# A change to a kernel

A Trainium2 kernel in raw Bass. Each change is traced through the code before it is run; then its result is given, and at the end why.

## The inputs

From the reference program:

~~~python
D_MODEL = 1024
BATCH = 1
SEQ = 256
DEPTH = 2
GRID_W = 64
N_Q_HEADS = 8
N_KV_HEADS = 2
HEAD_DIM = 64
Q_BLOCK = 128
ROPE_THETA = 10000.0
ATTN_WIDTH = N_Q_HEADS * HEAD_DIM
KV_WIDTH = N_KV_HEADS * HEAD_DIM
SGU_GROUPS = 8
SGU_WIDTH = 512
SGU_GROUP_DIM = SGU_WIDTH // SGU_GROUPS
SGU_CHUNK = 128
Q_END = ATTN_WIDTH
K_END = Q_END + KV_WIDTH
V_END = K_END + KV_WIDTH
Z_END = V_END + 2 * SGU_WIDTH
GA_END = Z_END + D_MODEL
IN_COLS = GA_END + D_MODEL
N_EXPERTS = 64
TOP_K = 8
N_GROUPS = 8
TOPK_GROUPS = 4
EXPERT_FF = 256
SHARED_FF = 256
ROUTED_SCALE = 2.5
MOE_BLOCK = 128
ALPHA = (2 * DEPTH) ** 0.25
BETA = (8 * DEPTH) ** -0.25
D_A = D_MODEL // 2
HEAD_A = 64
N_HEADS_A = D_A // HEAD_A
LORA_DECAY = 64
LORA_ICLR = 64
LORA_GATE = 128
N_DIR = 2
C_RWKV = 3 * D_A + N_DIR * LORA_DECAY + N_DIR * LORA_ICLR + LORA_GATE
RWKV_SPLITS = [D_A, 2 * D_A, 3 * D_A, 3 * D_A + N_DIR * LORA_DECAY,
               3 * D_A + N_DIR * LORA_DECAY + N_DIR * LORA_ICLR]
def setup_inputs(seed=0):
    out = dict(first_inputs(seed))
    for name, value in second_inputs(seed + 1).items():
        if name != "x":
            out[name + "_2"] = value
    return out
def setup_inputs(seed=0):
    import zlib
    import numpy as np
    out = dict(_drawn_inputs(seed))
    spreads = {}
    factors = {'q_scale': 8.0,
     'k_scale': 8.0,
     'sgu_ln_g': 7.632,
     'sgu_ln_b': 8.0,
     'b_spatial': 8.0,
     'norm_ffn1_2': 3.84,
     'k_k_2': 27.564,
     'ln_x_g_2': 24.168,
     'ln_x_b_2': 20.463,
     'q_gain_2': 5.321,
     'k_gain_2': 5.486,
     'subln_g_2': 14.353,
     'norm_ffn2_2': 5.274}
    for name, (base, spread) in spreads.items():
        noise = np.random.default_rng([zlib.crc32(name.encode()), seed]).standard_normal(out[name].shape)
        drawn = base * np.exp(spread * noise) if base else spread * noise
        out[name] = __import__('jax').numpy.asarray(drawn.astype(out[name].dtype))
    for name, factor in factors.items():
        out[name] = (out[name] * factor).astype(out[name].dtype)
    return out
~~~

## The kernel

This version passes the check below. Parts that the changes do not touch are left out, as marked.

~~~python
import math
from contextlib import ExitStack
import numpy as np
import concourse.bass as bass
from concourse import mybir
from concourse.alu_op_type import AluOpType as ALU
ACT = mybir.ActivationFunctionType
F32 = mybir.dt.float32
F32R = mybir.dt.float32r
AX = mybir.AxisListType.X
P = 128
D = 1024
S = 256
DT = D // P
MT = S // P
DEPTH = 2
BANK = 512
# ... lines 18 to 26 left out
E, TOPK, NG, PG, KEEP_G = 64, 8, 8, 8, 4
OCT = 8
FF = 256
# ... lines 30 to 43 left out
CH = 64
# ... lines 45 to 47 left out
CAP = 64
STATIC = E // 2
SPILL = S * TOPK // (CAP + 1)
SPILL_COLS = 32
PAIRS = STATIC + SPILL_COLS // 2
TURN_COLS = E + SPILL_COLS
A_SLOTS, A_W = 4, 4096
B_SLOTS, B_W = 4, 2048
# ... lines 56 to 68 left out
    def take(self, key, bank):
        assert key not in self.uses, key
        self.uses[key] = (bank, self.count[bank])
        self.count[bank] += 1
    def claim(self, pe, key):
        b, n = self.uses[key]
        assert self.claims[b] == n, key
        self.claims[b] += 1
        if n:
            pe.wait_ge(self.freed[b], n)
        return self.t[b]
    def fill(self, ins, key):
        ins.then_inc(self.filled[self.uses[key][0]], 1)
    def read(self, eng, key):
        b, n = self.uses[key]
        eng.wait_ge(self.filled[b], n + 1)
        return self.t[b]
    def free(self, ins, key):
        ins.then_inc(self.freed[self.uses[key][0]], 1)
    def evacuated(self, eng, key):
        b, n = self.uses[key]
        eng.wait_ge(self.freed[b], n + 1)
# ... lines 91 to 100 left out
class Splits:
# ... lines 102 to 108 left out
    def part(self, name, arena, at, lo, n):
        view = arena[:, lo:lo + n]
        self.twin(view, name, at + 4 * lo)
        return view
# ... lines 113 to 124 left out
    def value(self, ap):
        return self(ap).bitcast(F32)
def first_block(nc, a, x_tok, consts):
    with ExitStack() as ctx:
        def sb(name, shape):
            return ctx.enter_context(nc.sbuf_tensor("f_" + name, shape, F32))
        parts_of = Splits(nc, ctx, "f_")
        def sem(name):
            return ctx.enter_context(nc.semaphore("f_" + name))
        ident, cosr, sinr, jlt = consts["ident"], consts["cos"], consts["sin"], consts["jlt"]
# ... lines 135 to 137 left out
        ARENA = 16384
        arena_at = nc.sbuf_base
        arena = sb("arena", [P, ARENA])
        chosen = ctx.enter_context(nc.sbuf_tensor("f_chosen", [P, SPILL_COLS], mybir.dt.int32))
        lnp = sb("lnp", [P, 2, D])
        gate_b = sb("gate_b", [P, D])
        silu_g = sb("silu_g", [P, 2, BANK])
        hid = parts_of.buffer("hid", [P, 2, BANK])
# ... lines 146 to 159 left out
        def part(n):
            at[0] += n
            assert at[0] <= ARENA, at
            return arena[:, at[0] - n:at[0]]
        tmp = part(2560)
        p_tok = part(MT * TOKC).rearrange("p (m c) -> p m c", m=MT)
        gates = part(2 * DT * S).rearrange("p (t s) -> p t s", s=S)
        turned = part(2304)
        qT = part(4 * S).rearrange("p (t s) -> p t s", s=S)
        kT = part(KVH * S).rearrange("p (t s) -> p t s", s=S)
        wsT = part(SG * P).rearrange("p (g i) -> p g i", g=SG)
        oaT = part(4 * S).rearrange("p (t s) -> p t s", s=S)
        obT = wsT.rearrange("p g i -> p (g i)").rearrange("p (t s) -> p t s", s=S)
        qkr = turned[:, 0:MT * QKW].rearrange("p (m c) -> p m c", m=MT)
        kdup = turned[:, MT * QKW:MT * QKW + MT * 4 * HD * 2]
        kdup = kdup.rearrange("p (m c) -> p m c", m=MT)
        yT = turned[:, 0:DT * S].rearrange("p (t s) -> p t s", s=S)
        v_ln = p_tok[:, :, 0:SGU]
        u0, v0 = QKW + KVW, QKW + KVW + SGU
        prob = tmp[:, 0:1024].rearrange("p (b m s) -> p b m s", b=2, m=MT)
        probT = tmp[:, 1024:2048].rearrange("p (b t s) -> p b t s", b=2, t=MT)
# ... lines 181 to 194 stand in the diff
        pwT = arena[0:E, 10240:10240 + 2 * S]
        spill = arena[0:E, 11264:11264 + 4 + 3 * SPILL_COLS]
        iota_cap, iota_spill = consts["moe"][:, 0:CAP], consts["moe"][0:E, 64:96]
        earlier_e, row_of_e = consts["moe"][0:E, 96:160], consts["moe"][0:E, 160:161].broadcast_to([E, P])
        minus_cap, first_row = consts["moe"][0:E, 161:162].broadcast_to([E, P]), consts["moe"][:, 162:163]
        ones_sq, upto = one[:, :].broadcast_to([P, P]), consts["moe"][:, 168:296]
        ws_nat = hid[:, :, :].rearrange("p a b -> p (a b)").rearrange("p (g j) -> p g j", g=SG)
        sums = hid_high
        late_sums, late_part = [lnp[:, h, :].rearrange("p (b c) -> p b c", b=2) for h in range(2)]
        sgu_ln = silu_g
        s_go = sem("layer_cleared")
        names = ["a_slot0", "a_slot1", "a_slot2", "a_slot3", "b_slot0", "b_slot1", "b_slot2",
                 "b_slot3", "early_summed", "late_summed", "early_used", "late_used", "pool_steps", "cond_ready", "mod_ready",
# ... lines 208 to 214 stand in the diff
        cleared = range(min(nums), max(nums) + 1)
        assert len(cleared) == len(nums) and s_go.num not in cleared
        params_landed, ln1_landed, ln2_landed = sem("params_landed"), sem("ln1_landed"), sem("ln2_landed")
        a_landed = [each[f"a_slot{i}"] for i in range(A_SLOTS)]
        b_landed = [each[f"b_slot{i}"] for i in range(B_SLOTS)]
        early_summed, late_summed = each["early_summed"], each["late_summed"]
        early_used, late_used = each["early_used"], each["late_used"]
        pool_steps = each["pool_steps"]
        mod_ready, rotated = each["mod_ready"], each["rotated"]
        vln_ready, gated_ready, max_ready = each["vln_ready"], each["gated_ready"], each["max_ready"]
        prob_ready, merged, var_ready = each["prob_ready"], each["merged"], each["var_ready"]
        std_ready, x_ready, weights_ready = each["std_ready"], each["x_ready"], each["weights_ready"]
        dve_steps, x_high_ready, x_low_ready = each["dve_steps"], each["x_high_ready"], each["x_low_ready"]
# ... lines 228 to 234 stand in the diff
        arrived, cond_ready = each["arrived"], each["cond_ready"]
        rows_landed = each["rows_landed"]
        filled = [each[f"bank_filled{i}"] for i in range(8)]
        freed = [each[f"bank_freed{i}"] for i in range(8)]
        banks = Banks([ctx.enter_context(nc.psum_tensor(f"f_bank{i}", [P, BANK], F32)) for i in range(8)],
                      filled, freed)
# ... lines 241 to 278 left out
        banks.take("router", 2)
        for g in range(2):
            banks.take(("gate2", g), g)
# ... lines 282 to 303 stand in the diff
            return b % 3 == 2
        def statics(slots, first, n):
            return sum(1 for t in range(n % slots, n + 1, slots) if t < first or not spills((t - first) // 2))
# ... lines 307 to 323 left out
        last_use |= {a_wa: ("branch", DT - 1), a_wb: ("branch", DT - 1), a_out: ("out", 0, 1),
                     a_out + 1: ("out", 1, 1), a_shared: ("u", "shared")}
        def slotA(n):
            return ringA[:, n % A_SLOTS, :]
        def slotB(n):
            return ringB[:, n % B_SLOTS, :]
# ... lines 330 to 340 left out
        def leave(eng, l):
            eng.nop().then_inc(arrived, 1)
# ... lines 343 to 346 left out
        def _(sp):
            with sp.Fori(0, DEPTH) as l:
# ... lines 349 to 383 left out
                def gate_up_down(nA, nB, srcs):
                    gu = slotA(nA).rearrange("p (h k c) -> p h k c", h=2, k=DT)
# ... lines 386 to 389 left out
                    sp.dma_start(slotB(nB).rearrange("p (k c) -> p k c", k=2),
                                 srcs[2].rearrange("(k p) c -> p k c", p=P)
                                 ).then_inc(b_landed[nB % B_SLOTS], 16)
# ... lines 393 to 396 left out
                def gate_up(turn, e):
# ... lines 398 to 401 left out
                    for half, name in enumerate(("w_gate", "w_up")):
                        sp.dma_start(slotA(a_exp + turn)[:, half * 2048:(half + 1) * 2048],
                                     a[name][l, e].rearrange("(p k) c -> p (k c)", p=P)
                                     ).then_inc(a_landed[(a_exp + turn) % A_SLOTS], 16)
                def down_rows(turn, e):
                    if turn == B_SLOTS - 1:
                        sp.wait_ge(shared_done, 1)
                    elif turn >= B_SLOTS:
                        banks.read(sp, ("down", (turn - B_SLOTS) // 2, 1))
                    sp.dma_start(slotB(1 + turn), a["w_down"][l, e].rearrange("(p k) c -> p (k c)", p=P)
                                 ).then_inc(b_landed[(1 + turn) % B_SLOTS], 16)
# ... lines 413 to 424 left out
                sp.wait_ge(arrived, 4)
                sp.sem_clear(cleared)
                sp.nop().then_inc(s_go, 1)
        @block.gpsimd
        def _(pool):
            with pool.Fori(0, DEPTH) as l:
# ... lines 431 to 460 left out
                def fetch(dst, name, turn, landed):
                    i = turn - E
# ... lines 463 to 467 left out
                for b in filter(spills, range(PAIRS)):
                    banks.read(pool, ("up", b - 2))
# ... lines 470 to 474 left out
                    banks.read(pool, ("down", b - 2, 1))
                    for j in range(2):
                        n = 1 + 2 * b + j
                        fetch(slotB(n), "w_down", columns(b) + j, spill_b[spill_pairs(b) % 2 * 2 + j])
# ... lines 479 to 481 left out
        def _(pe):
            mm = nc.tensor.matmul
            turn = nc.tensor.transpose
            def landed(n):
                pe.wait_ge(a_landed[n % A_SLOTS], 32 * (n // A_SLOTS + 1))
            def to_features(name, src, n_banks):
                for b in range(n_banks):
                    ps = banks.claim(pe, (name, b))
                    for t in range(2):
                        for m in range(MT):
                            o = t * S + m * P
                            last = turn(ps[:, o:o + P], src[:, m, (2 * b + t) * P:(2 * b + t + 1) * P],
                                        ident[:, :])
                    banks.fill(last, (name, b))
            def gate_rows(name, first):
                for g in range(2):
                    ps = banks.claim(pe, (name, g))
                    for t in range(4):
                        j = first + 4 * g + t
                        last = mm(ps[:, t * P:(t + 1) * P], mod[:, j:j + 1].broadcast_to([P, P]),
                                  ident[:, :], start=True, stop=True)
                    banks.fill(last, (name, g))
            def hidden(ps, w):
                for t in range(2):
                    for k in range(DT):
# ... lines 507 to 528 stand in the diff
                    if spills(b):
                        o = spill_pairs(b)
                        pe.wait_ge(spill_a[o % 2 * 2 + j], l * (32 * n_spilled) + 32 * (o // 2 + 1))
                    else:
                        pe.wait_ge(a_landed[n % A_SLOTS], 32 * statics(A_SLOTS, a_exp, n))
                    gu.append(slotA(n).rearrange("p (h k c) -> p h k c", h=2, k=DT))
# ... lines 535 to 541 stand in the diff
                banks.evacuated(pe, ("hidT", b))
                wd = []
                for j in range(2):
# ... lines 545 to 548 left out
                    else:
                        pe.wait_ge(b_landed[n % B_SLOTS], 16 * statics(B_SLOTS, 1, n))
                    wd.append(slotB(n).rearrange("p (k c) -> p k c", k=2))
                for n in range(2):
                    ps = banks.claim(pe, ("down", b, n))
                    for k in range(2):
                        for j in range(2):
                            last = mm(ps[j * CAP:(j + 1) * CAP, :], hidT[:, k, j * CAP:(j + 1) * CAP],
                                      wd[j][:, k, n * 512:(n + 1) * 512], start=(k == 0), stop=(k == 1))
# ... lines 558 to 573 stand in the diff
            def add_to_tokens(b, n, m):
                if m == 0:
                    banks.evacuated(pe, ("down", b, n))
                    if n == 0:
                        banks.evacuated(pe, ("selT", b))
                for part in (y_high, y_low):
                    last = mm(banks.t[2 * m + n][:, :], parts_of(selT[:, b % 2, m * P:(m + 1) * P]),
                              parts_of(part[:, n, :]), start=False, stop=False, skip_group_check=True)
                return last
            pe.wait_ge(consts["landed"], consts["count"])
            pe.wait_ge(consts["x_landed"], 32)
            with pe.Fori(0, DEPTH) as l:
# ... lines 586 to 588 left out
                banks.fill(turn(ps[:, 0:ROWS], rows[:, :], ident[0:ROWS, 0:ROWS]), "cols")
# ... lines 590 to 719 left out
                for i in range(4):
                    m, half = i // 2, i % 2
                    ps = banks.claim(pe, ("x_tok", i))
                    for q in range(4):
                        last = turn(ps[:, q * P:(q + 1) * P], hT[:, 4 * half + q, m * P:(m + 1) * P], ident[:, :])
# ... lines 725 to 732 left out
                gate_rows("gate2", 5 * DT)
                landed(a_shared)
                shared = slotA(a_shared).rearrange("p (h k c) -> p h k c", h=2, k=DT)
                ps = banks.claim(pe, ("g", "shared"))
                banks.fill(hidden(ps, shared[:, 0]), ("g", "shared"))
# ... lines 738 to 743 left out
                for m in range(MT):
                    last = mm(ps[0:E, 2 * E:2 * E + 1], mask[:, m, :], one[:, :], start=(m == 0), stop=(m == MT - 1))
# ... lines 746 to 751 stand in the diff
                for n, src in enumerate((place_of, weight_of)):
                    for m in range(MT):
                        last = turn(ps[0:E, n * S + m * P:n * S + (m + 1) * P], src[:, m, 0:E], ident[:, :])
                banks.fill(last, "turned")
# ... lines 756 to 811 stand in the diff
        def _(act):
            f = nc.scalar.activation
# ... lines 814 to 816 left out
            def modulate(name, bank, shift, scale):
                ps = banks.read(act, (name, bank))
                for t in range(2):
                    j = 2 * bank + t
                    last = f(hT[:, j, :], ps[:, t * S:(t + 1) * S], ACT.Identity,
                             bias=mod[:, shift + j:shift + j + 1], scale=modp1[:, scale + j:scale + j + 1])
# ... lines 823 to 831 stand in the diff
                f(cond[:, :], cols[:, MODS + SG:ROWS], ACT.Silu).then_inc(cond_ready, 1)
                act.wait_ge(mod_ready, 1)
# ... lines 834 to 852 left out
                for h in range(QH + 1):
                    if 1 <= h <= 4:
                        take_gates(3 + h)
                    if h < QH:
# ... lines 857 to 860 left out
                        for m in range(MT):
                            last = f(prob[:, h % 2, m, :], ps[:, m * S:(m + 1) * S], ACT.Exp,
                                     bias=small[:, 104 + 2 * (h % 2) + m:105 + 2 * (h % 2) + m],
                                     scale=HD ** -0.5,
# ... lines 865 to 879 left out
                for i in range(4):
                    m, half = i // 2, i % 2
                    ps = banks.read(act, ("x_tok", i))
                    f(parts_of(x_high[:, m, :, half * 64:(half + 1) * 64]).rearrange("p k s -> p s k"),
# ... lines 884 to 893 stand in the diff
                        f(silu_t, ps[:, 0:FF], ACT.Silu).then_inc(silu_ready, 1)
# ... lines 895 to 911 stand in the diff
        def _(dve):
            v = nc.vector
# ... lines 914 to 917 left out
            with dve.Fori(0, DEPTH) as l:
                step = Chain(dve, dve_steps)
                def modulate(name, bank, shift, scale):
                    ps = banks.read(dve, (name, bank))
                    for t in range(2):
                        j = 2 * bank + t
                        last = ts(hT[:, j, :], ps[:, t * S:(t + 1) * S], modp1[:, scale + j:scale + j + 1],
                                  mod[:, shift + j:shift + j + 1], ALU.mult, ALU.add)
# ... lines 926 to 939 stand in the diff
                        banks.free(v.tensor_copy(gate_b[:, g * 512:(g + 1) * 512], ps[:, :]), (name, g))
                    for g in range(2):
                        banks.evacuated(dve, (name, g))
                def residual(ps, m, n, done):
                    t = tmp[:, 512 * n:512 * (n + 1)] if done is not None else \
                        silu_g[:, n, :]
# ... lines 946 to 953 left out
                def norm_x(n, landed, done):
# ... lines 955 to 964 left out
                    for m in range(MT):
                        last = ts(x_tok[:, m, :], x_tok[:, m, :], mv[:, m, 0:1], small[:, 64 + m:65 + m],
                                  ALU.subtract, ALU.mult)
# ... lines 968 to 1116 left out
                for i in range(4):
                    m, half = i // 2, i % 2
                    dve.wait_ge(x_high_ready, i + 1)
                    ps = banks.t[banks.uses[("x_tok", i)][0]]
                    high, low = [part[:, m, :, half * 64:(half + 1) * 64] for part in (x_high, x_low)]
                    last = tt(parts_of(low).rearrange("p k s -> p s k"), ps[:, :].rearrange("p (s k) -> p s k", k=DT),
                              parts_of.value(high).rearrange("p k s -> p s k"), ALU.subtract)
                    banks.free(last, ("x_tok", i))
                dve.nop().then_inc(x_low_ready, 4)
# ... lines 1126 to 1158 left out
                dve.nop().then_inc(mask_ready, 1)
# ... lines 1160 to 1162 left out
                v.scalar_tensor_tensor(weight_of[:, :, 0:E], tokens(r(4)), ROUTED_SCALE,
# ... lines 1164 to 1166 left out
                dve.nop().then_inc(places_ready, 1)
                for b in range(2):
                    select(b)
                count = ps[0:E, MT * E:MT * E + 1]
                step(ts(spill[:, 0:1], count, CAP + 0.5, None, ALU.is_gt))
                step(v.scalar_tensor_tensor(spill[:, 1:2], count, 2 * CAP + 0.5, spill[:, 0:1], ALU.is_gt, ALU.add))
                last = v.scalar_tensor_tensor(spill[:, 2:3], count, 3 * CAP + 0.5, spill[:, 1:2], ALU.is_gt, ALU.add)
# ... lines 1174 to 1179 stand in the diff
                banks.evacuated(dve, "before")
                step(ts(since, iota_spill, spill[:, 3:4], None, ALU.subtract))
# ... lines 1182 to 1192 stand in the diff
                                  ps[:, n * 64:(n + 1) * 64].rearrange("p (m e) -> p m e", m=MT))
# ... lines 1194 to 1221 stand in the diff
                    for n in range(2):
                        residual(banks.t[2 * m + n], m, n, None)
                norm_x(4, ln2_landed, 2)
                leave(dve, l)
def second_block(nc, a, x_tok, consts):
    with ExitStack() as ctx:
        def sb(name, shape):
            return ctx.enter_context(nc.sbuf_tensor("s_" + name, shape, F32))
        parts_of = Splits(nc, ctx, "s_")
        def sem(name):
            return ctx.enter_context(nc.semaphore("s_" + name))
        ident = consts["ident"]
# ... lines 1234 to 1243 left out
        ARENA = 29072
        arena_at = nc.sbuf_base
        arena = sb("arena", [P, ARENA])
# ... lines 1247 to 1267 left out
        def view(lo, n, dims=None, **kw):
            assert lo + n <= ARENA, (lo, n)
            ap = arena[:, lo:lo + n]
            return ap.rearrange(dims, **kw) if dims else ap
        ringB = parts_of.part("ringB", arena, arena_at, 0, B_SLOTS * B_W).rearrange("p (b c) -> p b c", b=B_SLOTS)
        silu_g = view(8192, 1024, "p (b c) -> p b c", b=2)
        hid = parts_of.part("hid", arena, arena_at, 9216, 1024).rearrange("p (b c) -> p b c", b=2)
# ... lines 1275 to 1331 left out
        each = {n: sem(n) for n in names}
# ... lines 1333 to 1336 left out
        b_landed = [each[f"b_slot{i}"] for i in range(B_SLOTS)]
# ... lines 1338 to 1348 left out
        merged, dve_steps, arrived = each["merged"], each["dve_steps"], each["arrived"]
# ... lines 1350 to 1352 left out
        banks = Banks([ctx.enter_context(nc.psum_tensor(f"s_bank{i}", [P, BANK], F32)) for i in range(8)],
                      filled, freed)
# ... lines 1355 to 1452 left out
        def slotB(n):
            return ringB[:, n % B_SLOTS, :].rearrange("p (k c) -> p k c", k=2)
# ... lines 1455 to 1457 left out
        def leave(eng, l):
            eng.nop().then_inc(arrived, 1)
            eng.wait_ge(s_go, l + 1)
        @block.sync
        def _(sp):
            with sp.Fori(0, DEPTH) as l:
# ... lines 1464 to 1472 left out
                def load_up(f, s):
# ... lines 1474 to 1476 left out
                    gu = slotA(n).rearrange("p (h k c) -> p h k c", h=2, k=DT)
# ... lines 1478 to 1481 left out
                def load_down(f, s):
# ... lines 1483 to 1485 left out
                    sp.dma_start(slotB(s), w[l, s * FF:(s + 1) * FF, :].rearrange("(k p) c -> p k c", p=P)
                                 ).then_inc(b_landed[s % B_SLOTS], 16)
# ... lines 1488 to 1519 left out
                sp.wait_ge(arrived, 4)
                sp.sem_clear(cleared)
                sp.nop().then_inc(s_go, 1)
# ... lines 1523 to 1545 left out
        def _(pe):
            mm = nc.tensor.matmul
            turn = nc.tensor.transpose
# ... lines 1549 to 1576 left out
            def ffn(f, l):
# ... lines 1578 to 1586 left out
                for s in range(STEPS + 1):
                    if s < STEPS:
                        n = ffn_first[f] + s
                        pe.wait_ge(lowA_ready, (f // 2) * STEPS + s + 1)
                        gu, gu_high = [w.rearrange("p (h k c) -> p h k c", h=2, k=DT)
# ... lines 1592 to 1596 left out
                    if s:
# ... lines 1598 to 1600 left out
                        wd = slotB(r)
# ... lines 1602 to 1875 left out
        def _(act):
# ... lines 1877 to 1882 left out
            def take(key, dst, view_, func=ACT.Copy, **kw):
                banks.free(f(dst, view_(banks.read(act, key)), func, **kw), key)
            def split_up(k, s):
# ... lines 1886 to 1889 left out
                f(parts_of(highA[:, s % 2, :]), slotA(n), ACT.Copy).then_inc(highA_ready, 1)
            def split_down(k, s):
                fills = s // B_SLOTS + 1 + (k // 2) * ((STEPS - 1 - s % B_SLOTS) // B_SLOTS + 1)
                act.wait_ge(b_landed[s % B_SLOTS], 16 * fills)
                if s >= 2:
                    act.wait_ge(down_done, (k // 2) * (STEPS - 1) + s - 1)
                f(parts_of(highB[:, s % 2, :]), ringB[:, s % B_SLOTS, :], ACT.Copy).then_inc(highB_ready, 1)
            def norm(k, at):
# ... lines 1898 to 1908 left out
                for b in range(2):
                    key = ("xT", k, b)
                    ps = banks.read(act, key)
                    for t in range(2):
                        j = 2 * b + t
                        last = f(hT[:, j, :], ps[:, t * S:(t + 1) * S], ACT.Copy, scale=cols[:, at + j:at + j + 1])
                        if k != 1:
                            last = f(parts_of(hT_high[:, j, :]), ps[:, t * S:(t + 1) * S], ACT.Copy,
                                     scale=cols[:, at + j:at + j + 1])
# ... lines 1918 to 1926 left out
            with act.Fori(0, DEPTH) as l:
# ... lines 1928 to 1972 left out
                for d in range(2):
# ... lines 1974 to 1987 left out
                    f(Bt, cs.rearrange("p (t s) -> p t s", s=S), ACT.Exp, scale=DECAY).then_inc(exps_ready, 1)
# ... lines 1989 to 2019 left out
        def _(dve):
# ... lines 2021 to 2027 left out
            with dve.Fori(0, DEPTH) as l:
# ... lines 2029 to 2034 left out
                def variance(out, in_, scale, eps):
                    ts(out, in_, scale, eps, ALU.mult, ALU.add).then_inc(var_ready, 1)
                def norm(k, at):
# ... lines 2038 to 2058 left out
                    if k != 1:
                        for b in range(4):
                            banks.evacuated(dve, ("xT", k, b))
                            two = slice(2 * b, 2 * b + 2)
                            tt(parts_of(hT[:, two, :]), hT[:, two, :], parts_of.value(hT_high[:, two, :]),
                               ALU.subtract).then_inc(hT_split, 1)
                def split_up(k, s):
                    w = slotA(ffn_first[k] + s)
                    dve.wait_ge(highA_ready, (k // 2) * STEPS + s + 1)
                    tt(parts_of(w), w, parts_of.value(highA[:, s % 2, :]), ALU.subtract).then_inc(lowA_ready, 1)
                def split_down(k, s):
                    w = ringB[:, s % B_SLOTS, :]
                    dve.wait_ge(highB_ready, (k // 2) * STEPS + s + 1)
                    tt(parts_of(w), w, parts_of.value(highB[:, s % 2, :]), ALU.subtract).then_inc(lowB_ready, 1)
                def ffn(k):
# ... lines 2074 to 2094 left out
                    dve.nop().then_inc(x_ready, 1)
# ... lines 2096 to 2194 left out
                for d in range(2):
# ... lines 2196 to 2208 left out
                    tt(ce, cs, sw, ALU.subtract).then_inc(cum_ready, 1)
# ... lines 2210 to 2227 left out
                    for duo in range(2):
# ... lines 2229 to 2260 left out
                        for q in range(2):
# ... lines 2262 to 2266 left out
                            dve.nop().then_inc(inv_ready, 1)
# ... lines 2268 to 2272 left out
                    for n, c in enumerate(scan_order[d]):
                        o, m = (c % 2) * CH, c // 2
                        part = slice(o, o + CH)
                        if n == 0:
                            v.tensor_copy(SA[part, m, :], SA0[part, m, :]).then_inc(sa_ready, 1)
                        else:
# ... lines 2279 to 2282 left out
                            dve.nop().then_inc(sa_ready, 1)
# ... lines 2284 to 2331 left out
                dve.nop().then_inc(oa_ready, 1)
# ... lines 2333 to 2354 left out
                dve.nop().then_inc(x_ready, 1)
# ... lines 2356 to 2364 left out
            "ident": sb("ident", [P, P]),
# ... lines 2366 to 2447 left out
~~~

## The check

Each version is built for the chip and then run in the instruction-level simulator with its race detector on. The run must end, and the outputs must be finite and agree with the reference within bounds. A version can fail by a data race, a semaphore race, a deadlock, NaN or inf, wrong values, a read of memory that it has not written, or a refusal by the build. The simulator fills memory that was never written with NaN and refuses most reads of bytes that still belong to an earlier tile.

## Change 1, to the kernel above

~~~diff
--- before.py
+++ after.py
@@ -181,14 +181,14 @@
         router = tmp[:, 0:9 * MT * E].rearrange("p (n c) -> p n c", n=9)
         place_of = arena[:, 1152:1152 + MT * TURN_COLS].rearrange("p (m e) -> p m e", m=MT)
         weight_of = arena[:, 1344:1344 + MT * TURN_COLS].rearrange("p (m e) -> p m e", m=MT)
-        weight_col = arena[:, 1536:1537]
+        weight_col = arena[:, 1536:1538]
         silu_t = arena[:, 1600:1856]
         h_tok = arena[:, 1856:2112].rearrange("p (k q) -> p k q", k=2)
         hidT = arena[:, 2112:2368].rearrange("p (k s) -> p k s", k=2)
         x_high = parts_of.part("x_high", arena, arena_at, 2560, 2048).rearrange("p (m k q) -> p m k q", m=MT, k=DT)
         x_low = parts_of.part("x_low", arena, arena_at, 4608, 2048).rearrange("p (m k q) -> p m k q", m=MT, k=DT)
-        picked = arena[:, 6656:8704].rearrange("p (b k s) -> p b k s", b=2, k=DT)
-        sel = parts_of.part("sel", arena, arena_at, 8704, 1024).rearrange("p (b m s) -> p b m s", b=4, m=MT)
+        picked = arena[:, 12288:16384].rearrange("p (g k s) -> p g k s", g=2, k=DT)
+        sel = parts_of.part("sel", arena, arena_at, 6656, 1536).rearrange("p (g m s) -> p g m s", g=3, m=MT)
         selT = parts_of.part("selT", arena, arena_at, 9728, 512).rearrange("p (b s) -> p b s", b=2)
         y_high = parts_of.part("y_high", arena, arena_at, 10240, 1024).rearrange("p (n c) -> p n c", n=2)
         y_low = parts_of.part("y_low", arena, arena_at, 11264, 1024).rearrange("p (n c) -> p n c", n=2)
@@ -208,7 +208,7 @@
                  "rotated", "vln_ready", "gated_ready", "max_ready", "prob_ready", "merged", "var_ready",
                  "std_ready", "x_ready", "weights_ready", "dve_steps", "rows_landed", "x_high_ready", "x_low_ready",
                  "mask_ready", "places_ready", "spilled", "columns_ready", "chosen_ready", "shared_hidden", "shared_done", "sel_ready",
-                 "silu_ready", "h_ready", "y_high_ready", "routed_done", "arrived"]
+                 "silu_ready", "y_high_ready", "routed_done", "arrived"]
         names += [f"bank_filled{i}" for i in range(8)] + [f"bank_freed{i}" for i in range(8)]
         each = {n: sem(n) for n in names}
         nums = [s.num for s in each.values()]
@@ -228,7 +228,7 @@
         mask_ready, places_ready, spilled = each["mask_ready"], each["places_ready"], each["spilled"]
         columns_ready, chosen_ready = each["columns_ready"], each["chosen_ready"]
         shared_hidden, shared_done, sel_ready = each["shared_hidden"], each["shared_done"], each["sel_ready"]
-        silu_ready, h_ready = each["silu_ready"], each["h_ready"]
+        silu_ready = each["silu_ready"]
         y_high_ready, routed_done = each["y_high_ready"], each["routed_done"]
         spill_a, spill_b = [[sem(f"spill_{r}{j}") for j in range(4)] for r in "ab"]
         n_spilled = SPILL_COLS // 4
@@ -282,22 +282,21 @@
         banks.take(("g", "shared"), 4)
         banks.take("places", 6)
         banks.take(("u", "shared"), 5)
+        for q in range(4):
+            banks.take(("pick", 0, q), (3, 7, 6, 2)[q])
         banks.take("turned", 7)
         banks.take("before", 6)
         banks.take("spill", 7)
         for n in range(4):
             banks.take(("y", n), n)
-        for b in range(2):
-            for half in range(2):
-                banks.take(("pick", b, half), 5)
+        def picks(b):
+            return [(b // 2 + 1, 2 * (b % 2) + h) for h in range(2)] if b // 2 + 1 < PAIRS // 2 else []
         for b in range(PAIRS):
             banks.take(("up", b), 4)
+            banks.take(("hidT", b), 4)
             banks.take(("selT", b), 5)
-            if b + 2 < PAIRS:
-                banks.take(("pick", b + 2, 0), 5)
-            banks.take(("hidT", b), 5)
-            if b + 2 < PAIRS:
-                banks.take(("pick", b + 2, 1), 5)
+            for g, q in picks(b):
+                banks.take(("pick", g, q), 5)
             for n in range(2):
                 banks.take(("down", b, n), 6 + n)
         def spills(b):
@@ -507,22 +506,22 @@
                         last = mm(ps[:, t * S:(t + 1) * S], w[:, k, t * P:(t + 1) * P], hT[:, k, :],
                                   start=(k == 0), stop=(k == DT - 1))
                 return last
-            def pick(b, half):
-                ps = banks.claim(pe, ("pick", b, half))
-                if half == 0:
-                    pe.wait_ge(sel_ready, b + 1)
-                for q in range(4):
-                    k = 4 * half + q
+            def pick(g, q):
+                ps = banks.claim(pe, ("pick", g, q))
+                if q == 0:
+                    pe.wait_ge(sel_ready, 2 * g + 2)
+                for h in range(2):
                     for m in range(MT):
                         for x, part in enumerate((x_high, x_low)):
-                            last = mm(ps[:, q * P:(q + 1) * P], parts_of(part[:, m, k, :]),
-                                      parts_of(sel[:, b % 4, m, :]), start=(m == 0 and x == 0),
+                            last = mm(ps[:, h * S:(h + 1) * S], parts_of(part[:, m, 2 * q + h, :]),
+                                      parts_of(sel[:, g % 3, m, :]), start=(m == 0 and x == 0),
                                       stop=(m == MT - 1 and x == 1))
-                banks.fill(last, ("pick", b, half))
+                banks.fill(last, ("pick", g, q))
             def up(b):
                 ps = banks.claim(pe, ("up", b))
-                for half in range(2):
-                    banks.evacuated(pe, ("pick", b, half))
+                if b % 2 == 0:
+                    for q in range(4):
+                        banks.evacuated(pe, ("pick", b // 2, q))
                 gu = []
                 for j in range(2):
                     n = a_exp + 2 * b + j
@@ -535,7 +534,7 @@
                 for k in range(DT):
                     for j in range(2):
                         last = mm(ps[j * CAP:(j + 1) * CAP, :].rearrange("p (h c) -> p h c", h=2),
-                                  picked[:, b % 2, k, j * CAP:(j + 1) * CAP], gu[j][:, :, k, :],
+                                  picked[:, b // 2 % 2, k, (2 * (b % 2) + j) * CAP:(2 * (b % 2) + j + 1) * CAP], gu[j][:, :, k, :],
                                   start=(k == 0), stop=(k == DT - 1))
                 banks.fill(last, ("up", b))
             def down(b):
@@ -558,16 +557,16 @@
                     banks.fill(last, ("down", b, n))
             def turn_selection(b):
                 ps = banks.claim(pe, ("selT", b))
-                for m in range(MT):
-                    turn(ps[:, m * P:(m + 1) * P], parts_of.value(sel[:, b % 4, m, :]), ident[:, :])
+                mine = [parts_of.value(sel[:, b // 2 % 3, m, (b % 2) * P:(b % 2 + 1) * P]) for m in range(MT)]
+                for m in range(MT):
+                    turn(ps[:, m * P:(m + 1) * P], mine[m], ident[:, :])
                 c = columns(b)
                 for m in range(MT):
-                    last = mm(ps[:, S:S + 2], parts_of.value(sel[:, b % 4, m, :]), weight_of[:, m, c:c + 2],
+                    last = mm(ps[:, S:S + 2], mine[m], weight_of[:, m, c:c + 2],
                               start=(m == 0), stop=(m == MT - 1))
                 banks.fill(last, ("selT", b))
             def turn_hidden(b):
                 ps = banks.claim(pe, ("hidT", b))
-                pe.wait_ge(h_ready, b + 1)
                 for k in range(2):
                     last = turn(ps[:, k * P:(k + 1) * P], h_tok[:, k, :], ident[:, :])
                 banks.fill(last, ("hidT", b))
@@ -746,6 +745,10 @@
                 banks.fill(last, "places")
                 ps = banks.claim(pe, ("u", "shared"))
                 banks.fill(hidden(ps, shared[:, 1]), ("u", "shared"))
+                for lo_hi in (x_high_ready, x_low_ready):
+                    pe.wait_ge(lo_hi, 4)
+                for q in range(4):
+                    pick(0, q)
                 pe.wait_ge(places_ready, 1)
                 pe.wait_ge(weights_ready, 1)
                 ps = banks.claim(pe, "turned")
@@ -756,56 +759,45 @@
                 pe.wait_ge(spilled, 1)
                 ps = banks.claim(pe, "before")
                 banks.fill(mm(ps[0:E, 0:1], earlier_e, spill[:, 2:3], start=True, stop=True), "before")
-                for half in range(2):
-                    for lo_hi in (x_high_ready, x_low_ready):
-                        if half == 0:
-                            pe.wait_ge(lo_hi, 4)
-                    pick(0, half)
-                banks.evacuated(pe, "turned")
-                pe.wait_ge(columns_ready, 1)
-                ps = banks.claim(pe, "spill")
-                one_of, counts = spill[:, 4:4 + SPILL_COLS], spill[:, 4 + SPILL_COLS:4 + 2 * SPILL_COLS]
-                for m in range(MT):
-                    o = m * SPILL_COLS
-                    mm(ps[:, o:o + SPILL_COLS], pwT[:, m * P:(m + 1) * P], one_of, start=True, stop=False)
-                    mm(ps[:, o:o + SPILL_COLS], minus_cap, counts, start=False, stop=True)
-                for m in range(MT):
-                    o = (2 + m) * SPILL_COLS
-                    mm(ps[:, o:o + SPILL_COLS], pwT[:, S + m * P:S + (m + 1) * P], one_of, start=True, stop=True)
-                banks.fill(mm(ps[:, 4 * SPILL_COLS:5 * SPILL_COLS], row_of_e, one_of, start=True, stop=True), "spill")
-                for half in range(2):
-                    pick(1, half)
-                pe.wait_ge(b_landed[0], 16)
-                pe.wait_ge(shared_hidden, 1)
-                wd = slotB(0).rearrange("p (k c) -> p k c", k=2)
-                for m in range(MT):
+                def shared_down(m):
+                    wd = slotB(0).rearrange("p (k c) -> p k c", k=2)
                     for n in range(2):
                         ps = banks.claim(pe, ("y", 2 * m + n))
                         for k in range(2):
                             o = k * S + m * P
                             last = mm(ps[:, :], hid[:, 0, o:o + P], wd[:, k, n * 512:(n + 1) * 512],
                                       start=(k == 0), stop=False, skip_group_check=True)
-                last.then_inc(shared_done, 1)
+                    return last
+                pe.wait_ge(b_landed[0], 16)
+                pe.wait_ge(shared_hidden, 1)
+                shared_down(0)
+                banks.evacuated(pe, "turned")
+                pe.wait_ge(columns_ready, 1)
+                ps = banks.claim(pe, "spill")
+                one_of, counts = spill[:, 4:4 + SPILL_COLS], spill[:, 4 + SPILL_COLS:4 + 2 * SPILL_COLS]
+                for m in range(MT):
+                    o = m * SPILL_COLS
+                    mm(ps[:, o:o + SPILL_COLS], pwT[:, m * P:(m + 1) * P], one_of, start=True, stop=False)
+                    mm(ps[:, o:o + SPILL_COLS], minus_cap, counts, start=False, stop=True)
+                for m in range(MT):
+                    o = (2 + m) * SPILL_COLS
+                    mm(ps[:, o:o + SPILL_COLS], pwT[:, S + m * P:S + (m + 1) * P], one_of, start=True, stop=True)
+                banks.fill(mm(ps[:, 4 * SPILL_COLS:5 * SPILL_COLS], row_of_e, one_of, start=True, stop=True), "spill")
+                shared_down(1).then_inc(shared_done, 1)
                 for b in range(PAIRS + 1):
                     if b < PAIRS:
                         up(b)
                     if b:
                         down(b - 1)
                     if b < PAIRS:
+                        turn_hidden(b)
                         turn_selection(b)
-                    if b:
-                        for m in range(MT):
-                            add_to_tokens(b - 1, 0, m)
-                    if b + 2 < PAIRS:
-                        pick(b + 2, 0)
-                    if b:
-                        last = add_to_tokens(b - 1, 1, 0)
-                    if b < PAIRS:
-                        turn_hidden(b)
-                    if b:
-                        last = add_to_tokens(b - 1, 1, 1)
-                    if b + 2 < PAIRS:
-                        pick(b + 2, 1)
+                    for h in range(2):
+                        if b:
+                            for m in range(MT):
+                                last = add_to_tokens(b - 1, h, m)
+                        if picks(b):
+                            pick(*picks(b)[h])
                 last.then_inc(routed_done, 1)
                 leave(pe, l)
         @block.scalar
@@ -823,9 +815,9 @@
                 banks.free(last, (name, bank))
             def take(key, dst, view, func=ACT.Copy):
                 banks.free(f(dst, view(banks.read(act, key)), func), key)
-            def take_picked(b, half):
-                take(("pick", b, half), picked[:, b % 2, 4 * half:4 * half + 4, :],
-                     lambda ps: ps[:, :].rearrange("p (k s) -> p k s", k=4))
+            def take_picked(g, q):
+                take(("pick", g, q), picked[:, g % 2, 2 * q:2 * q + 2, :],
+                     lambda ps: ps[:, :].rearrange("p (k s) -> p k s", k=2))
             with act.Fori(0, DEPTH) as l:
                 take("cols", cols[:, :], lambda ps: ps[:, 0:ROWS])
                 banks.evacuated(act, "cols")
@@ -884,10 +876,9 @@
                       ps[:, :].rearrange("p (s k) -> p s k", k=DT), ACT.Copy).then_inc(x_high_ready, 1)
                 take("router", router[:, 0, :], lambda ps: ps[:, 0:MT * E], ACT.Sigmoid)
                 take(("g", "shared"), silu_g[:, 0, :], lambda ps: ps[:, :], ACT.Silu)
+                for q in range(4):
+                    take_picked(0, q)
                 take("turned", pwT[:, :], lambda ps: ps[0:E, :])
-                for b in range(2):
-                    for half in range(2):
-                        take_picked(b, half)
                 for b in range(PAIRS + 1):
                     if b < PAIRS:
                         ps = banks.read(act, ("up", b))
@@ -895,17 +886,17 @@
                     if b:
                         for n in range(2):
                             ps = banks.read(act, ("down", b - 1, n))
-                            f(parts_of(y_high[:, n, :]), ps[:, :], ACT.Copy).then_inc(y_high_ready, 1)
+                            f(parts_of(y_high[:, n, :]), ps[:, :], ACT.Identity,
+                              scale=weight_col[:, (b - 1) % 2:(b - 1) % 2 + 1]).then_inc(y_high_ready, 1)
                     if b < PAIRS:
                         ps = banks.read(act, ("selT", b))
                         f(parts_of(selT[:, b % 2, :]), ps[:, 0:S], ACT.Copy)
                         for j in range(2):
                             o = j * CAP
-                            last = f(weight_col[o:o + CAP, :], ps[o:o + CAP, S + j:S + j + 1], ACT.Copy)
+                            last = f(weight_col[o:o + CAP, b % 2:b % 2 + 1], ps[o:o + CAP, S + j:S + j + 1], ACT.Copy)
                         banks.free(last, ("selT", b))
-                    if b + 2 < PAIRS:
-                        for half in range(2):
-                            take_picked(b + 2, half)
+                    for g, q in picks(b):
+                        take_picked(g, q)
                 roots(4, MT)
                 leave(act, l)
         @block.vector
@@ -926,14 +917,17 @@
                     banks.free(last, (name, bank))
                 def select(b):
                     c = columns(b)
-                    out = parts_of(sel[:, b % 4, :, :]).rearrange("p m (j s) -> p m j s", j=2)
+                    out = parts_of(sel[:, b // 2 % 3, :, (b % 2) * P:(b % 2 + 1) * P])
+                    out = out.rearrange("p m (j s) -> p m j s", j=2)
                     tt(out, spread(spread(iota_cap, 1, 2), 1, MT), spread(place_of[:, :, c:c + 2], 3, CAP),
                        ALU.is_equal).then_inc(sel_ready, 1)
                 def split_down(b, n):
                     dve.wait_ge(y_high_ready, 2 * b + n + 1)
                     ps = banks.t[6 + n]
-                    banks.free(tt(parts_of(y_low[:, n, :]), ps[:, :], parts_of.value(y_high[:, n, :]),
-                                  ALU.subtract), ("down", b, n))
+                    banks.evacuated(dve, ("selT", b))
+                    banks.free(v.scalar_tensor_tensor(parts_of(y_low[:, n, :]), ps[:, :], weight_col[:, b % 2:b % 2 + 1],
+                                                      parts_of.value(y_high[:, n, :]), ALU.mult, ALU.subtract),
+                               ("down", b, n))
                 def take_gate(name):
                     for g in range(2):
                         ps = banks.read(dve, (name, g))
@@ -1174,6 +1168,12 @@
                 banks.free(last, "places")
                 banks.evacuated(dve, "places")
                 dve.nop().then_inc(spilled, 1)
+                take_gate("gate2")
+                ps = banks.read(dve, ("u", "shared"))
+                banks.evacuated(dve, ("g", "shared"))
+                banks.free(tt(hid[:, 0, :], silu_g[:, 0, :], ps[:, :], ALU.mult), ("u", "shared"))
+                banks.evacuated(dve, ("u", "shared"))
+                dve.nop().then_inc(shared_hidden, 1)
                 ps = banks.read(dve, "before")
                 one_of, counts, since = [spill[:, 4 + n * SPILL_COLS:4 + (n + 1) * SPILL_COLS] for n in range(3)]
                 banks.free(v.tensor_copy(spill[:, 3:4], ps[0:E, 0:1]), "before")
@@ -1182,11 +1182,6 @@
                 step(ts(counts, since, -0.5, None, ALU.is_gt))
                 step(v.scalar_tensor_tensor(one_of, since, spill[:, 2:3], counts, ALU.is_lt, ALU.mult))
                 v.scalar_tensor_tensor(counts, since, 1.0, one_of, ALU.add, ALU.mult).then_inc(columns_ready, 1)
-                ps = banks.read(dve, ("u", "shared"))
-                banks.evacuated(dve, ("g", "shared"))
-                banks.free(tt(hid[:, 0, :], silu_g[:, 0, :], ps[:, :], ALU.mult), ("u", "shared"))
-                banks.evacuated(dve, ("u", "shared"))
-                dve.nop().then_inc(shared_hidden, 1)
                 ps = banks.read(dve, "spill")
                 for n, dst in enumerate((place_of, weight_of)):
                     v.tensor_copy(dst[:, :, E:TURN_COLS],
@@ -1194,28 +1189,24 @@
                 banks.free(ts(chosen[:, :], ps[:, 128:128 + SPILL_COLS], first_row[:, :], None, ALU.add), "spill")
                 banks.evacuated(dve, "spill")
                 dve.nop().then_inc(chosen_ready, 1)
-                select(2)
-                take_gate("gate2")
+                for b in range(2, 4):
+                    select(b)
                 for b in range(PAIRS + 1):
+                    if b < PAIRS:
+                        dve.wait_ge(silu_ready, b + 1)
+                        ps = banks.read(dve, ("up", b))
+                        last = tt(h_tok.rearrange("p k q -> p q k"), silu_t.rearrange("p (q k) -> p q k", k=2),
+                                  ps[:, FF:2 * FF].rearrange("p (q k) -> p q k", k=2), ALU.mult)
+                        banks.free(last, ("up", b))
                     if b:
                         split_down(b - 1, 0)
                     if b < PAIRS:
-                        dve.wait_ge(silu_ready, b + 1)
-                        banks.evacuated(dve, ("selT", b))
-                        ps = banks.read(dve, ("up", b))
-                        last = v.scalar_tensor_tensor(
-                            h_tok.rearrange("p k q -> p q k"), silu_t.rearrange("p (q k) -> p q k", k=2), weight_col,
-                            ps[:, FF:2 * FF].rearrange("p (q k) -> p q k", k=2), ALU.mult, ALU.mult)
-                        banks.free(last, ("up", b))
-                        banks.evacuated(dve, ("up", b))
-                        dve.nop().then_inc(h_ready, 1)
+                        ps = banks.read(dve, ("hidT", b))
+                        banks.free(v.tensor_copy(hidT, ps[:, 0:S].rearrange("p (k s) -> p k s", k=2)), ("hidT", b))
                     if b:
                         split_down(b - 1, 1)
-                    if b < PAIRS:
-                        ps = banks.read(dve, ("hidT", b))
-                        banks.free(v.tensor_copy(hidT, ps[:, 0:S].rearrange("p (k s) -> p k s", k=2)), ("hidT", b))
-                    if b + 3 < PAIRS:
-                        select(b + 3)
+                    if b + 4 < PAIRS:
+                        select(b + 4)
                 dve.wait_ge(routed_done, 1)
                 step(ts(first_row[:, :], first_row[:, :], float(E * P), None, ALU.add))
                 for m in range(MT):
~~~

### Trace

1. Hunks in order.
 - Layout: `weight_col` becomes 1536:1538, `picked` 12288:16384 (two groups of 8x256), `sel` 6656:8192 (three groups of 2x256).
 - Semaphores: `h_ready` goes.
 - Banks: `("pick",0,q)` takes 3, 7, 6, 2. `hidT` moves to bank 4; later picks share bank 5 with `selT`.
 - PE: `pick(g,q)`, `up`, `turn_selection`, `turn_hidden`, the prologue and the loop are reordered.
 - ACT: `take_picked(g,q)`; `y_high` is scaled by `weight_col`, which is written in column `b % 2`.
 - DVE: `select`, `split_down`, an earlier `take_gate("gate2")` and shared hidden, and the loop order.

2. Space. The `part` calls give tmp 0:2560, p_tok to 6144 (TOKC taken as 640+128+1024), gates to 10240, turned to 12544, then qT, kT, wsT and oaT to 16128. Thus `picked` lies over attention buffers and the tail of `turned`; `yT` ends at 12288. ACT writes `picked` only after `("pick",0,q)` is filled, behind all earlier PE reads of those buffers. `sel` lies in the former gates, as the old `picked` did; its writer is DVE. The gates' readers are left out. `weight_of` ends at 1536 and `silu_t` starts at 1600, so the second column is free.

3. Bank order on PE. Bank 7: pick(0,1), turned, spill, down(.,1). Bank 6: places, pick(0,2), before, down(.,0). Bank 2: router, pick(0,3), y2. Bank 3: pick(0,0), y3. Bank 4: up(0), hidT(0), up(1). Bank 5: u shared, selT(0), pick(1,0), pick(1,1), selT(1). The claims follow the same order, so the assert `self.claims[b] == n` holds.

4. Can the prologue deadlock? pick(0,0) needs `sel_ready` 2, from `select(0)` and `select(1)`, which need "places", already filled. pick(0,2) needs "places" freed, which DVE does without further PE work. ACT takes picks 0..3 before "turned"; PE fills them in that order. `shared_down(0)` needs banks 0 and 1, freed by `take_gate("gate2")`, now ahead of "before". No cycle.

5. Is `h_tok` still protected without `h_ready`? `claim(("hidT", b))` waits for bank 4's previous free, which is `banks.free(last, ("up", b))` on the very instruction that writes `h_tok`. Its overwrite at b+1 follows DVE's read of hidT(b). The same free chain guards `silu_t`: up(b) waits for hidT(b-1) to be freed.

6. `sel` rotation. At DVE b=2, `select(6)` writes group 3, slot 0, last read by turn_selection(1). DVE has seen hidT(2) filled, and PE issues that after turn_selection(1); matmuls complete in program order. Counts: pick(1) wants 4, supplied by `range(2, 4)`; pick(2) at PE b=2 wants 6, supplied at DVE b=1. pick(23) wants 48, reached by `select(47)` at b=43.

7. `picked` rotation. Group 2 overwrites slot 0 at ACT b=2, after up(2) is filled, hence after up(0) and up(1). `up(b)` for odd b relies on the even wait. Column `(2*(b%2)+j)*CAP` matches the `sel` halves. Shapes: 2x256 = 512 columns, one bank.

8. Values: each row of `y` is one token slot, so scaling after the down product equals scaling `h_tok`. `y_low` = ps*w - `y_high`, with one PSUM tensor input; legal for VectorE.

9. `weight_col` against DVE: `split_down(b)` waits `banks.evacuated(dve, ("selT", b))`. Overwriting column b%2 at ACT b follows down(b-1,n) filled, whose claim needed down(b-2,n) freed by DVE. Both orders hold.

10. `weight_col` against ACT itself. This read is new: before, only DVE read it, after an evacuated wait. Now ACT writes it in iteration b and uses it as `scale=` in iteration b+1. The Trainium skill's VectorE page warns that a same-engine read-after-write with no semaphore is unsafe, and names a ScalarE result used as the next op's `scale` operand as read stale; FIFO issue is not completion. Which wait on ACT covers the write?
 - b=0: ACT next waits for pick(1,0) filled. PE's claim of that bank 5 use waited for selT(0) to be freed, which is the increment of the last `weight_col` write. Covered transitively.
 - b=20: `picks(20)` gives group 11; the same cover.
 - b=46: 46//2+1 = 24 is not below PAIRS//2 = 24, so `picks` is empty. b=47 likewise. The cover is gone.

11. Does another path cover b=47? ACT's next wait after the two `weight_col` copies is `banks.read(act, ("down", 47, 0))`. PE's `down(47)` waits for hidT(47) evacuated, down(46,n) freed and the slots. DVE's free of down(46,n) waited for selT(46), not selT(47). The last selT wait on PE before it is in add_to_tokens(46): selT(46) again. hidT(47) is filled before turn_selection(47). Pair 47 spills (47 % 3 == 2), and the pool's waits are fills of up(45) and down(45,1), no frees of selT(47). So nothing orders the write of `weight_col[:, 1:2]` with its use as scale, and no ACT instruction stands between them.

12. b=46: ACT then does up(47)'s Silu and reads down(46). Chain: hidT(46) freed, down(45,n) freed, selT(45). selT(46) is absent. One Silu intervenes, yet no semaphore orders the pair either.

13. Is such a wait considered necessary by this code? `take("cols", ...)` is followed by `banks.evacuated(act, "cols")` before ACT reads `cols`, and DVE uses `step` for its chains. Whether the detector reports same-engine pairs is not printed; these lines indicate that it does.

14. Loop tail: DVE at b=48 does only its two splits, then waits `routed_done`; PE's final add follows both down evacuations. It ends.

15. Weighing: banks, rotations, counts and values hold. The one open access is ACT's unordered read of its own `weight_col` for the last two pairs, unordered on every schedule. Forecast: a data race on `weight_col`, first met at pair 46 or 47 of layer 0. The remaining doubt is whether in-order ACT execution is accepted as an order.

Verdict before the run: it fails with a data race (chance of passing: 36 in 100).

### Result

The version failed with a data race.

~~~text
RaceCondition: Single-core race (core 0)
READ(f_arena) without proper synchronization with prior op WRITE(f_arena) which is Activation instruction #444, but this READ is only synchronized with Activation instructions through #442.
Prior Instruction I-6453 : ACT Activation out=[dt.float32@f_arena_set+1536:[[16384, 64], [1, 1]]] in=[dt.float32@f_bank5_set+256:[[512, 64], [1, 1]], 0, 1, 0] func=ActivationFunctionType.Copy 
Current Instruction I-6458 : ACT Activation wait:S[f_bank_filled6]>=56 out=[dt.float32r@f_y_high_parts_80_set:[[1024, 128], [1, 512]]] in=[dt.float32@f_bank6_set:[[512, 128], [1, 512]], 0, dt.float32@f_arena_set+1536:[[16384, 128], [1, 1]], 0] func=ActivationFunctionType.Identity  update:S[f_y_high_ready]++1
~~~

## Trying a fix

Steps 10 and 12 found it. I-6453 (#444) is the `j = 0` copy into `weight_col` column 0, at `b = 46`; I-6458 scales `("down", 46, 0)` by it. `bank_filled6` at 56 orders ACT only through #442. ACT needs selT's free count before scaling.

~~~diff
--- before.py
+++ after.py
@@ -885,4 +885,5 @@
                         f(silu_t, ps[:, 0:FF], ACT.Silu).then_inc(silu_ready, 1)
                     if b:
+                        banks.evacuated(act, ("selT", b - 1))
                         for n in range(2):
                             ps = banks.read(act, ("down", b - 1, n))
~~~

The free of `("selT", b - 1)` rides on the second `weight_col` copy, after the first in ACT order, so one wait covers both halves for every pair, 47 included. ACT issued that increment one iteration earlier, so no cycle forms. Later bank 5 frees follow the counted one. The column's reuse two pairs later is already ordered through `down`. The remaining risk is a second fault behind the first, in left-out readers of the reused arena. Chance of passing: 88 in 100.

The patched version passed the check.

The pass confirms that a wait on selT's free orders ACT's `scale` read after both copies, for pairs 46 and 47 alike; the patched version was not run on a chip. It cures the fault and keeps the whole change. Up to pair 45 the wait repeats an order that the bank 5 picks already give. Waiting after the copies, only where `picks(b)` is empty, would also serve.

## Why change 1 failed

The check's message reports a breach of this rule: ScalarE's read of its own earlier output needs a semaphore order or an explicit drain after that write. Before the change only DVE read `weight_col`, behind `banks.evacuated(dve, ("selT", b))`.

Harm on a chip is unclear. The Trainium skill's VectorE page reports stale `scale` operands for a ScalarE accumulator output used by the next op. Here a second copy and a Silu stand between for pair 46; for pair 47 the next ACT op is the reader, after a bank wait.

The trace in hindsight. The forecast was right. Step 10 decided it by running `picks(b)` to its last trips, and step 12 found the pair that the message shows. By step 11, pair 47 is a second instance, in column 1; the message does not show it, and step 11 rests in part on spill lines of PE and the pool that are left out. The patched version's wait covers it too.

Steps 10, 11 and 12 hold on a recount. Step 10 is loose where it says "a ScalarE result": the page's case is an accumulator output.

Step 2 rested on a left-out `TOKC` and left-out readers of the gates, and step 13 inferred that the detector reports same-engine pairs. The message settles that last doubt, and the pass settles the others only for the simulator.

To carry over. When a change makes an engine read what the same engine wrote, look for a semaphore order after that write, by a direct wait or through other engines. If the order comes only indirectly through optional work such as the next pick, run the last trips, where that work stops.
